# A change to a kernel

A Trainium2 kernel in raw Bass. Each change is traced through the code before it is run; then its result is given, and at the end why.

## The inputs

From the reference program:

~~~python
D_MODEL = 1024
BATCH = 1
SEQ = 1024
DEPTH = 1
CTX_LEN = 256
GRID_W = 64
N_MIXERS = 4
GROUP_WIDTH = D_MODEL // N_MIXERS
HEAD_DIM = 64
N_HEADS = GROUP_WIDTH // HEAD_DIM
CHUNK = 64
CONV_K = 3
GLA_GATE_RANK = 16
GLA_GATE_NORM = 16.0
RWKV_DECAY_RANK = 32
RWKV_A_RANK = 32
RWKV_G_RANK = 64
RWKV_GN_EPS = 64e-5
SSM_STATE = 128
SSM_GROUPS = 2
SSM_HPG = N_HEADS // SSM_GROUPS
SSM_XBC = GROUP_WIDTH + 2 * SSM_GROUPS * SSM_STATE
N_EXPERTS = 64
TOP_K = 8
EXPERT_DIM = 256
SHARED_DIM = 256
ROUTED_SCALE = 2.5
MOE_BLOCK = 128
RMS_EPS = 1e-6
IN_SPLITS = (
    GROUP_WIDTH, GROUP_WIDTH, GROUP_WIDTH, GROUP_WIDTH, GLA_GATE_RANK, GLA_GATE_RANK,
    GROUP_WIDTH, GROUP_WIDTH, GROUP_WIDTH, RWKV_DECAY_RANK, RWKV_DECAY_RANK, RWKV_A_RANK, RWKV_G_RANK,
    GROUP_WIDTH, SSM_XBC, N_HEADS, N_HEADS,
    3 * GROUP_WIDTH, GROUP_WIDTH, N_HEADS, N_HEADS, N_HEADS, N_HEADS,
)
IN_WIDTH = sum(IN_SPLITS)
kernel_name = "hymba_style_bidir_hybrid_moe_block"
~~~

The reference program's inputs, by name, type and shape:

~~~text
x: float32 [1, 1024, 1024]
c: float32 [1, 1024]
ctx: float32 [1, 256, 1024]
c_ctx: float32 [1024]
norm1_g: float32 [1, 1024]
norm2_g: float32 [1, 1024]
w_mod: float32 [1, 1024, 6144]
b_mod: float32 [1, 6144]
w_in: float32 [1, 1024, 4056]
w_out: float32 [1, 1024, 1024]
gla_gate_w2: float32 [1, 2, 16, 256]
gla_gate_b: float32 [1, 2, 256]
gla_norm_g: float32 [1, 256]
rwkv_w_w2: float32 [1, 2, 32, 256]
rwkv_w0: float32 [1, 2, 256]
rwkv_a_w2: float32 [1, 32, 256]
rwkv_a0: float32 [1, 256]
rwkv_g_w2: float32 [1, 64, 256]
rwkv_k_k: float32 [1, 256]
rwkv_k_a: float32 [1, 256]
rwkv_r_k: float32 [1, 4, 64]
rwkv_ln_g: float32 [1, 256]
rwkv_ln_b: float32 [1, 256]
ssm_conv_w: float32 [1, 3, 3, 768]
ssm_conv_b: float32 [1, 768]
ssm_A_log: float32 [1, 2, 4]
ssm_dt_bias: float32 [1, 2, 4]
ssm_D: float32 [1, 4]
ssm_norm_g: float32 [1, 256]
dn_conv_w: float32 [1, 3, 3, 768]
dn_A_log: float32 [1, 2, 4]
dn_dt_bias: float32 [1, 2, 4]
dn_norm_g: float32 [1, 256]
router_w: float32 [1, 1024, 64]
router_bias: float32 [1, 64]
exp_w_gate: float32 [1, 64, 1024, 256]
exp_w_up: float32 [1, 64, 1024, 256]
exp_w_down: float32 [1, 64, 256, 1024]
sh_w_gate: float32 [1, 1024, 256]
sh_w_up: float32 [1, 1024, 256]
sh_w_down: float32 [1, 256, 1024]
final_norm_g: float32 [1024]
~~~

## The kernel

This version passes the check below. Parts that the changes do not touch are left out, as marked.

~~~python
import concourse.bass as bass
from concourse import mybir
from contextlib import ExitStack
F32 = mybir.dt.float32
I32 = mybir.dt.int32
U32 = mybir.dt.uint32
ALU = mybir.AluOpType
ACT = mybir.ActivationFunctionType
AX = mybir.AxisListType
P = 128
D = 1024
KC = D // P
SEQ, CTX = 1024, 256
XT, CT = SEQ // P, CTX // P
NT = XT + CT
TOK = NT * P
GW = 256
NH, HD = 4, 64
GRID = 64
ROWS = SEQ // GRID
RMS_EPS = 1e-6
# ... lines 22 to 32 left out
B_R, B_WL, B_GL = 1056, 1824, 1920
# ... lines 34 to 36 left out
    def __init__(self, arena, at):
        self.arena, self.at = arena, at
# ... lines 39 to 42 left out
        view = self.arena[:, self.at:self.at + n]
# ... lines 44 to 57 left out
    def __init__(self, eng, sem):
        self.eng, self.sem, self.n, self.shift = eng, sem, 0, 0
# ... lines 60 to 72 left out
def over(ap, n):
    return ap.unsqueeze(2).to_broadcast([ap.shape[0], ap.shape[1], n])
def each(ap, n):
    return ap.unsqueeze(1).to_broadcast([ap.shape[0], n, ap.shape[1]])
def rsqrt(nc, chain, x, y, t):
    chain(nc.vector.tensor_scalar(t.bitcast(I32), x.bitcast(I32), 1, None, ALU.arith_shift_right))
    chain(nc.vector.tensor_scalar(y.bitcast(I32), t.bitcast(I32), -1.0, float(0x5f3759df), ALU.mult, ALU.add))
    for _ in range(3):
        chain(nc.vector.tensor_tensor(t, y, y, ALU.mult))
        chain(nc.vector.scalar_tensor_tensor(t, t, -0.5, x, ALU.mult, ALU.mult))
        chain(nc.vector.scalar_tensor_tensor(y, t, 1.5, y, ALU.add, ALU.mult))
class Phase:
    def __init__(self, nc):
        self.nc, self.held = nc, []
    def semaphore(self, name):
        self.held.append(self.nc.alloc_semaphore(name))
        return self.held[-1]
# ... lines 90 to 123 left out
    TT = nc.gpsimd.tensor_tensor
# ... lines 125 to 142 left out
    sem = lambda n: ctx.semaphore(n)
# ... lines 144 to 147 left out
    sq, xn_ready, turned, out = (sem("squares_summed"), sem("xn_ready"), sem("x_turned"),
                                 [sem("h_written_by_act"), sem("h_written_by_dve")])
    rows_done, rows_out, cols_done, cols_out, vch = (
        sem("mod_rows_done"), sem("mod_rows_out"), sem("mod_columns_turned"), sem("mod_columns_out"), sem("front_chain"))
    W = cr.take(2, KC, D)
    X = cr.take(NT, D)
# ... lines 154 to 157 left out
    ss, rs, ri, rt = (cr.take(NT) for _ in range(4))
    junk = k.hT[:, 0, 0:D]
    ps = k.ps
# ... lines 161 to 167 left out
        def _(pool):
            nc.gpsimd.memset(sc, 0.0).then_inc(zeroed, 1)
            constants(nc, k, pool, made, ident_made)
# ... lines 171 to 261 left out
    def __init__(self, nc, k, sem, slots, cr, sections, c, w_mod, bank):
        self.nc, self.k, self.slots, self.sections, self.c, self.bank = nc, k, slots, sections, c, k.ps[bank]
        self.view = w_mod[0].rearrange("(p c) (s n) -> s p c n", c=KC, s=6)
        self.sc, self.cc, self.R = cr.take(KC, 32), cr.take(KC), cr.take(512)
        self.zeroed, self.c_in, self.sc_rdy, self.used = (sem("mod_zeroed"), sem("condition_loaded"),
                                                          sem("condition_silu"), sem("mod_piece_used"))
        self.piece_in = [sem(f"mod_slot{n}_loaded") for n in range(len(slots))]
        self.rows_out = sem("mod_rows_out")
# ... lines 270 to 299 left out
    sem = lambda n: ctx.semaphore("gla_" + n)
# ... lines 301 to 305 left out
    O = W0.rearrange("p (d t) (s n) -> p d (t s) n", d=2, s=2)
    top = cr.at
# ... lines 308 to 310 left out
    S, SM, tmp, tmp2 = cr.take(2, 2, 2 * HD), cr.take(2, 2, HD), cr.take(2, 2, HD), cr.take(2, 2, HD)
    glT, W2 = cr.take(TOK), cr.take(2 * GW)
# ... lines 313 to 316 left out
    pad, next_in = sem("next_dt_w_padded"), sem("next_weights_loaded")
    view = w_in[0].rearrange("(p c) n -> p c n", c=KC)
    LOW = 3
    ROW = 32 * LOW
    wg_in, qk_in, vg_in, w2_in = (sem("low_w_loaded"), [sem(f"qk_w_{c}_loaded") for c in range(KC // 2)],
                                  sem("vg_w_loaded"), sem("gate_w_loaded"))
# ... lines 323 to 330 left out
    cum, exps, scaled, qk_turned, turned_out = (sem("cumulated"), sem("exps"), sem("scaled"), sem("qk_turned"),
                                                sem("qk_turned_out"))
    inner, inner_out = sem("inner_results"), sem("inner_results_out")
    score, update, masked, middle, state, result, result_out, vch = (sem("scores"), sem("updates"), sem("masked"),
                                                                     sem("middle_state"), sem("state"), sem("result"),
                                                                     sem("result_out"), sem("dve_chain"))
# ... lines 337 to 351 left out
        at = GW if (g == 0 and t < CT) else 0
# ... lines 353 to 376 left out
        def _(pool):
            nc.gpsimd.memset(CH, 0.0).then_inc(ch_zero, 1)
            pool.wait_ge(ch_zero, 1)
            nc.gpsimd.tensor_copy(CH[:, 2 * NT - 2:2 * NT], k.blk[64][:, 0:P:64]).then_inc(ch_made, 1)
            nc.gpsimd.memset(S[:, 0], 0.0).then_inc(s_zero, 1)
            pool.wait_ge(done, NPROD)
            nc.gpsimd.memset(next_dt[:, :, 2 * NH:32], 0.0).then_inc(pad, 1)
# ... lines 384 to 447 left out
            def turn(i, d):
                pe.wait_ge(scaled, 2 * i + d + 1)
                for n in range(4):
                    last = nc.tensor.transpose(pt[d][:, n * P:(n + 1) * P], QK[:, i % 2, d, n * P:(n + 1) * P],
                                               k.ident)
                last.then_inc(qk_turned, 1)
# ... lines 454 to 641 left out
    def __init__(self, nc, k, sem, left, gain, cr, mod, b_mod, norm2_g, y_dram):
        self.nc, self.k, self.gain, self.mod, self.b_mod, self.norm2_g, self.y_dram = (nc, k, gain, mod, b_mod,
                                                                                       norm2_g, y_dram)
        self.O, self.G = left
        self.ss, self.rs, self.rt = (cr.take(XT * NH) for _ in range(3))
        self.bcol, self.gcol, self.modc = cr.take(2, KC), cr.take(KC), cr.take(2, KC)
        self.silu, self.ready, self.written, self.turned, self.vec_in = (
            sem("gla_silu"), sem("gla_ready"), sem("gla_written"), sem("mod_columns"), sem("mod_vectors_loaded"))
# ... lines 650 to 653 left out
    def store(self, sp):
        sp.wait_ge(self.ready, 1)
        write_out(sp, self.O[:, 0], self.y_dram, 0, self.written)
# ... lines 657 to 660 left out
    def turn(self, pe, bank):
        pe.wait_ge(self.mod.rows_out, 1)
        for m in range(4):
            last = self.nc.tensor.transpose(bank[:, m * P:(m + 1) * P], self.mod.R[:, m * P:(m + 1) * P], self.k.ident)
        last.then_inc(self.turned, 1)
    def rows(self, dve, chain):
        nc, Y, SQ = self.nc, self.O[:, 0], self.O[:, 1]
# ... lines 668 to 689 left out
def mamba(nc, k, ctx, cr, w_in, conv_w, conv_b, a_log, dt_bias, d_skip, norm_g, y_dram, c, w_mod, b_mod, norm2_g,
          left, high, own, spare, ahead):
    sem = lambda n: ctx.semaphore("ssm_" + n)
# ... lines 693 to 696 left out
    top = cr.at
    cr = Carve(cr.arena, high)
    U = cr.take(6, TOK)
# ... lines 700 to 708 left out
    post = GatedPost(nc, k, sem, left, gla_gain, cr, mod, b_mod, norm2_g, y_dram)
    view = w_in[0].rearrange("(p c) n -> p c n", c=KC)
# ... lines 711 to 714 left out
    taps_turned, taps_out, acc, csilu, tr, t_out, cch = (
        sem("taps_turned"), sem("taps_out"), sem("conv_sum_done"), sem("conv_silu_done"), sem("tile_turned"),
        sem("tile_out"), sem("conv_chain"))
# ... lines 718 to 740 left out
        def _(pool):
            mod.zero(pool)
# ... lines 743 to 810 left out
            def gated(pair):
                act.wait_ge(acc, pair + 1)
                lo = CTX if pair == 2 else 0
                for ct in (2 * pair, 2 * pair + 1):
                    nc.scalar.activation(C[:, ct, lo:], C[:, ct, lo:], ACT.Silu, bias=WC[:, 54 + ct:55 + ct]).then_inc(
                        csilu, 1)
# ... lines 817 to 868 left out
    cr = Carve(cr.arena, top)
    O = cr.take(2, XT, GW)
    top = cr.at
# ... lines 872 to 875 left out
    S, tmp, tmp2 = cr.take(2, GW), cr.take(2, GW), cr.take(2, GW)
    next_gain, next_skip, next_ba, next_w = ahead
    next_pad, next_in = sem("next_ba_w_padded"), sem("next_weights_loaded")
    masks_summed, sums_out, exp_sums, x_scales = (sem("masks_summed"), sem("sums_out"), sem("exp_of_sums"),
                                                  sem("x_scales"))
    sums_done, caps, xe_ready, exps, mixed, outs, closed, s_zero, vch = (
        sem("sums_done"), sem("caps"), sem("xe_ready"), sem("exps"), sem("mixed"), sem("outs_done"),
        sem("closed"), sem("state_zeroed"), sem("dve_chain"))
# ... lines 884 to 902 left out
        def _(pool):
            nc.gpsimd.memset(next_ba[:, :, 16:32], 0.0).then_inc(next_pad, 1)
# ... lines 905 to 1040 left out
class SkipPost:
    def __init__(self, nc, k, sem, left, gain, skip, cr, mod, y_dram):
        self.nc, self.k, self.gain, self.skip, self.mod, self.y_dram = nc, k, gain, skip, mod, y_dram
        self.O, self.T, self.Z = left
        self.SEL = cr.take(2, P)
        self.ss, self.rs, self.rt = (cr.take(XT * 2) for _ in range(3))
        self.sel_zero, self.picks, self.spread, self.added = (sem("picks_zeroed"), sem("picks_made"),
                                                              sem("mod_gates_spread"), sem("mod_gates_added"))
        self.silu, self.skipped, self.ready, self.written = (sem("ssm_silu"), sem("ssm_inputs_read"), sem("ssm_ready"),
                                                             sem("ssm_written"))
# ... lines 1051 to 1057 left out
    def store(self, sp):
        sp.wait_ge(self.ready, 1)
        write_out(sp, self.O[:, 1], self.y_dram, 1, self.written)
# ... lines 1061 to 1068 left out
    def rows(self, dve, chain):
        nc, Y, SQ = self.nc, self.O[:, 1], self.O[:, 0]
# ... lines 1071 to 1090 left out
def half(n):
    return slice(HD * n, HD * n + HD)
# ... lines 1093 to 1097 left out
class Halves:
    def __init__(self, nc, k, cr):
        self.strict, self.causal = cr.take(2, HD), cr.take(2, HD)
        self.b16, self.l32, self.l64, self.ident = (cr.take(HD) for _ in range(4))
# ... lines 1102 to 1112 left out
class Solve:
# ... lines 1114 to 1119 left out
    def __init__(self, nc, sem, cr, consts, banks):
        self.nc, self.c, self.banks = nc, consts, banks
        self.N0, self.N32, self.N64, self.Y = (cr.take(2, 8, HD) for _ in range(4))
        self.M, self.N, self.X, self.T = (cr.take(8, HD) for _ in range(4))
        self.pe_s, self.act_s, self.dve_s = sem("inv_products"), sem("inv_act_copies"), sem("inv_dve_results")
        self.turned, self.begun = sem("inv_first_turned"), sem("inv_first_sum")
# ... lines 1126 to 1196 left out
    def vector(self, dve, what, p):
        Y = self.Y[:, p % 2]
        flat = lambda b: b.rearrange("p x j -> p (x j)")
        turn = lambda dst, src: self.nc.vector.transpose(flat(dst), flat(src))
# ... lines 1201 to 1204 left out
        if what == "turn":
            turn(self.M, self.N0[:, p % 2]).then_inc(self.turned, 1)
            dve.wait_ge(self.turned, p + 1)
            self.nc.vector.tensor_tensor(Y, self.M, each(self.c.ident, 8), ALU.add).then_inc(self.begun, 1)
        elif what in ("square", "fourth"):
            if what == "square":
                dve.wait_ge(self.begun, p + 1)
            for n in range(2):
                self.act_done(dve, p, f"{what}{n}")
                turn(self.M[:, 4 * n:4 * n + 4], self.N[:, 4 * n:4 * n + 4]).then_inc(self.dve_s, 1)
# ... lines 1215 to 1222 left out
        elif what == "t32":
            self.dve_done(dve, p, "y8")
            turn(self.X, Y).then_inc(self.dve_s, 1)
        elif what == "y32":
            add("y32")
            self.dve_done(dve, p, "y32")
            turn(self.X, Y).then_inc(self.dve_s, 1)
        elif what == "y64":
            add("y64")
def convolved(nc, chain, U, C, WC, cts, n_ct, lo):
    grid = lambda buf, ct: buf[:, ct, CTX:].rearrange("p (r c) -> p r c", c=GRID)
    for ct in cts:
        last = nc.vector.tensor_scalar(C[:, ct, lo:], U[:, ct, lo:], WC[:, 4 * n_ct + ct:4 * n_ct + ct + 1], None, ALU.mult)
    chain(last)
    for tap in (0, 1, 2, 3, 5, 6, 7, 8):
# ... lines 1238 to 1248 left out
                last = nc.vector.scalar_tensor_tensor(o, U[:, ct, a + dc:b + dc], w, o, ALU.mult, ALU.add)
        if tap < 8:
# ... lines 1251 to 1258 stand in the diff
    C, ZT = cr.take(6, TOK), cr.take(2, TOK)
    TKV = cr.take(NCH, 4, HD)
# ... lines 1261 to 1263 left out
    cr = Carve(cr.arena, high[0])
    U = cr.take(6, TOK)
    SQ = U
    BAT, ID4 = cr.take(TOK), cr.take(16)
    ssm_gain, ssm_skip, WBA, W = own
    cr = Carve(cr.arena, high[1])
# ... lines 1270 to 1275 left out
    mod = LateModulation(nc, k, sem, [spare.take(2, D) for _ in range(2)], cr, (2, 5), c, w_mod, 6)
    post = SkipPost(nc, k, sem, left, ssm_gain, ssm_skip, cr, mod, y_dram)
    view = w_in[0].rearrange("(p c) n -> p c n", c=KC)
# ... lines 1279 to 1281 left out
    taps_turned, taps_out, acc, silu, ach, vch = (sem("taps_turned"), sem("taps_out"), sem("conv_sum_done"),
                                                  sem("conv_silu_done"), sem("rates_act_chain"), sem("rates_chain"))
    sq, small, grams = sem("squares"), sem("gates_turned"), sem("norms_summed")
    raw, u_rdy, e_rdy, w_rdy, l_rdy, gc_rdy, cum, cum_out, cols, tr = (
# ... lines 1286 to 1294 left out
    with nc.Block() as block:
        @block.sync
        def _(sp):
            mod.condition(sp)
            sp.dma_start(WR[0:TAPS, :], conv_w.rearrange("a kh kw (ct p) -> (a kh kw ct) p", p=P)).then_inc(taps_in, 16)
            sp.dma_start(par[:, 0], dt_bias.rearrange("a d h -> a (d h)").to_broadcast([P, 2 * NH])).then_inc(par_in, 16)
            sp.dma_start(par[:, 1], a_log.rearrange("a d h -> a (d h)").to_broadcast([P, 2 * NH])).then_inc(par_in, 16)
            sp.wait_ge(post.skipped, 1)
# ... lines 1303 to 1308 left out
        def _(pool):
            mod.zero(pool)
            post.picked(pool)
        @block.tensor
        def _(pe):
# ... lines 1314 to 1329 left out
            def turns(kind, n):
# ... lines 1331 to 1340 left out
                for c in range(4):
                    for q in range(2):
                        for a in range(2):
                            r = half(a)
                            to = (c * 2 + q) * HD
# ... lines 1346 to 1412 left out
        def _(act):
            chain = Chain(act, ach)
            def leave(lo, hi):
                for p in range(lo, hi):
                    m, (a, w) = mains[p]
                    act.wait_ge(done, p + 1)
                    dst = U[:, m, a:a + w] if m < 6 else ZT[:, m - 6, a:a + w]
# ... lines 1420 to 1422 left out
            def gated(pair):
# ... lines 1424 to 1467 left out
        def _(dve):
# ... lines 1469 to 1531 left out
            for n in (1, 3, 5, 7, 9):
# ... lines 1533 to 1541 stand in the diff
    MC3 = cr.take(8, HD)
    S, t1, t2, RHS, UU, TQ = (cr.take(4, HD) for _ in range(6))
# ... lines 1544 to 1553 left out
    xs = [(d, u, q) for d in range(2) for u in range(2) for q in range(2)]
    x8 = lambda b: b.rearrange("p (x j) -> p x j", x=8)
# ... lines 1556 to 1561 stand in the diff
                if p >= 1:
                    pe.wait_ge(arg2, p)
# ... lines 1564 to 1726 left out
        def _(dve):
# ... lines 1728 to 1791 left out
            def inverse(what, p):
                if what == "turn":
                    dve.wait_ge(n_off, p + 1)
                inv.vector(dve, what, p)
            weave(PAIRS, DELTA_ORDER, inverse,
                  {"rows": gram_k, "grams": key_grams, "query rows": gram_q, "query grams": query_grams,
# ... lines 1798 to 1805 stand in the diff
            if not 0 <= p + shift < pairs:
                continue
# ... lines 1808 to 1812 left out
DELTA_ORDER = (("square", 0), ("against 0", -1), ("y2", 0), ("solve 0", -1), ("decay 0", -1), ("fourth", 0),
               ("rows", 1), ("result 0", -1), ("y4", 0), ("grams", 1), ("split", 1), ("values", 1),
               ("key terms", 2), ("query terms", 2), ("eighth", 0), ("query rows", 1), ("y8", 0),
               ("against 1", -1), ("t32", 0), ("solve 1", -1), ("decay 1", -1), ("y32", 0), ("result 1", -1), ("turn", 1),
               ("t64", 0), ("query grams", 1), ("y64", 0))
WIDE_ORDER = (("square", 0), ("prepare keys", 1), ("right 0", -1), ("y2", 0), ("prepare queries", 1), ("solve 0", -1),
# ... lines 1819 to 1873 stand in the diff
    free_later = cr.at
    SIG = cr.take(4, TOK)
    CUM = cr.take(4, TOK)
    W = [Carve(cr.arena, cr.at - 4 * TOK).take(KC, 384)]
    WGT = cr.take(TOK)
# ... lines 1879 to 1883 left out
    KZ, KB, TV = cr.take(2, TOK), cr.take(2, TOK), cr.take(NCH, 2, HD)
    top = cr.at
    aT = cr.take(TOK)
# ... lines 1887 to 1900 stand in the diff
        sem("product_done"), sem("product_out"), sem("logits_ready"), sem("sigmoids_out"), sem("squares"),
        sem("square_sums"), sem("norm_logs"), sem("prep_chain"), sem("eps_set"))
    kap, tr, tv_out, cums, decs = (sem("keys_scaled"), sem("v_turned"), sem("v_out"), sem("cumulated"),
# ... lines 1904 to 1907 left out
    mains = [(m, to, span) for m, to in enumerate((2, 3, 4, 5, 0, 1)) for span in (blocks if to >= 2 else late)]
    bank = lambda p: k.ps[(p + 3) % 4]
    K_DONE, V_DONE, GATED = 6, 12, 9
    SQUARES, NORMS, ROOTS, TURNS = 7, 9, 10, 12
# ... lines 1912 to 1919 stand in the diff
            sp.wait_ge(w_zero, 1)
            for d in range(2):
                sp.dma_start(W2[32 * d:32 * d + 32, d * GW:(d + 1) * GW], w_w2[0, d]).then_inc(w2_in, 16)
            for j in range(4):
                sp.dma_start(A2[32 * j:32 * j + 32, :], a_w2[0]).then_inc(a2_in, 16)
            for g in range(6):
                src = w0[0:1, g // 2] if g < 4 else a0
                sp.dma_start(bias[:, g:g + 1], src[0:1, (g % 2) * P:(g % 2 + 1) * P].rearrange("a p -> p a")).then_inc(
                    b_in, 16)
            sp.dma_start(W[1][:, :, 0:P], view[:, :, B_R + 640:B_R + 768]).then_inc(vr_in, 16)
            sp.dma_start(W[1][:, :, P:384], view[:, :, B_R:B_R + GW]).then_inc(vr_in, 16)
# ... lines 1931 to 1939 stand in the diff
                                     stop=(c == KC - 1))
                for c in range(KC):
                    j = slice(32 * (c % 4), 32 * (c % 4) + 32)
                    last = nc.tensor.matmul(k.ps[n][j, 0:w], WL[:, c, P:160], k.hT[:, c, a:a + w], start=(c < 4),
                                            stop=(c >= 4))
                last.then_inc(low_done, 1)
            def logits(n):
                if n == 0:
                    pe.wait_ge(w2_in, 32)
# ... lines 1949 to 1967 stand in the diff
                a, w = blocks[n % 3]
                nc.tensor.matmul(k.ps[4 + n % 4][:, 0:w], k.blk[64], SQ[:, n // 3, a:a + w], start=True,
                                 stop=True).then_inc(ss, 1)
            def turn_v(n):
# ... lines 1972 to 1984 left out
                last.then_inc(tr, 1)
            for p, (m, to, (a, w)) in enumerate(mains):
                if p == 1:
                    pe.wait_ge(a_out, 3)
                if m == 3:
                    pe.wait_ge(vr_in, 32)
                if p >= 4:
                    pe.wait_ge(out, p - 3)
                for c in range(KC):
                    if p == 0 and c % 2 == 0:
                        pe.wait_ge(kv_in[c // 2], 16)
                    last = nc.tensor.matmul(bank(p)[:, 0:w], W[m // 3][:, c, (m % 3) * P:(m % 3 + 1) * P],
                                            k.hT[:, c, a:a + w], start=(c == 0), stop=(c == KC - 1))
                last.then_inc(done, 1)
# ... lines 1999 to 2004 stand in the diff
                for n in (2 * (p - TURNS), 2 * (p - TURNS) + 1):
# ... lines 2006 to 2008 left out
        def _(act):
            for n, (a, w) in enumerate(blocks):
                act.wait_ge(low_done, n + 1)
                nc.scalar.activation(WGT[0:64, a:a + w], k.ps[4 + n][0:64, 0:w], ACT.Tanh).then_inc(tanh, 1)
            for n, (a, w) in enumerate(blocks):
                nc.scalar.activation(WGT[64:P, a:a + w], k.ps[4 + n][64:P, 0:w], ACT.Sigmoid).then_inc(gate_in, 1)
            act.wait_ge(b_in, 96)
            act.wait_ge(eps_set, 1)
            for p, (m, to, (a, w)) in enumerate(mains):
                act.wait_ge(done, p + 1)
                nc.scalar.copy(RKV[:, to, a:a + w], bank(p)[:, 0:w]).then_inc(out, 1)
                for n in (2 * p, 2 * p + 1):
                    if n < len(jobs):
# ... lines 2022 to 2028 stand in the diff
                    for q in range(2):
                        last = nc.scalar.activation(SQ[:, q], KZ[:, q], ACT.Square)
                    last.then_inc(sq, 1)
                for n in (2 * (p - ROOTS), 2 * (p - ROOTS) + 1):
                    if 0 <= n < 6:
                        ja, jw = blocks[n % 3]
                        act.wait_ge(ss, n + 1)
                        if n == 0:
                            act.wait_ge(ss, 2)
                        nc.scalar.activation(SQ[:, n // 3, ja:ja + jw], k.ps[4 + n % 4][:, 0:jw], ACT.Ln,
                                             bias=bias[:, 6:7]).then_inc(ln, 1)
                if p == ROOTS + 2:
                    act.wait_ge(ln, 6)
                    nc.scalar.activation(SQ, SQ, ACT.Exp, scale=-0.5).then_inc(ln, 1)
                for n in (2 * (p - TURNS - 1), 2 * (p - TURNS - 1) + 1):
                    if 0 <= n < 4:
                        act.wait_ge(tr, n + 1)
                        nc.scalar.copy(TV[:, 4 * n:4 * n + 4], k.ps[6 + n % 2][:, :].rearrange(
                            "p (c q j) -> p c q j", c=4, q=2)).then_inc(tv_out, 1)
            act.wait_ge(tr, 5)
# ... lines 2049 to 2055 left out
        def _(dve):
            chain = Chain(dve, vch)
# ... lines 2058 to 2063 stand in the diff
                    r = half(a)
                    nc.vector.tensor_copy(H.strict[r, d], k.strict[d][r, r])
# ... lines 2066 to 2068 left out
            for n, (a, w) in enumerate(blocks):
                dve.wait_ge(low_done, n + 1)
                nc.vector.tensor_copy(aT[:, a:a + w], k.ps[n][:, 0:w]).then_inc(a_out, 1)
            chain(nc.vector.memset(M01, 1.0))
# ... lines 2073 to 2078 stand in the diff
            last.then_inc(kap, 1)
            dve.wait_ge(kap, 1)
            dve.wait_ge(sig, len(jobs))
# ... lines 2082 to 2101 left out
    cr = Carve(cr.arena, top)
# ... lines 2103 to 2106 left out
    S, t1 = (lo.take(4, HD) for _ in range(2))
# ... lines 2108 to 2115 left out
    tk_ps, tb_ps, tk, tb, rs, rhs, us, uu, outs, moved, o_done, och = (
# ... lines 2117 to 2130 left out
    with nc.Block() as block:
        @block.tensor
        def _(pe):
# ... lines 2134 to 2140 left out
            def turned(bank, src):
# ... lines 2142 to 2252 left out
        def _(pool):
            def gram_k(p):
                if p >= 2:
                    inv.pe_done(pool, p - 2, "t64")
                pool.wait_ge(n_rdy, p + 1)
                TT = nc.gpsimd.tensor_tensor
                TT(inv.N0[:, p % 2], NF, each(H.b16, 8), ALU.mult)
                TT(inv.N32[:, p % 2], NF, each(H.l32, 8), ALU.mult)
                TT(inv.N64[:, p % 2], NF, each(H.l64, 8), ALU.mult).then_inc(n_off, 1)
            weave(PAIRS, WIDE_ORDER, None, {"gram zb": gram_k})
# ... lines 2263 to 2357 left out
    cr = Carve(cr.arena, free_later)
    SQ, ON = cr.take(2 * XT, 2, HD), cr.take(2 * XT, 2, HD)
    mu, ms, rs_, rt = (cr.take(2 * XT * 2) for _ in range(4))
    RK, YT = cr.take(2, SEQ), cr.take(2, SEQ)
    cr = Carve(cr.arena, top - 3 * 2 * TOK)
    GT, G2 = cr.take(2, SEQ), cr.take(GW)
    wo_in = sem("post_w_out_loaded")
    g2_in, normed, rk_rdy, gate, bonus, tr2, scaled, yr, written, pch = (
        sem("post_g2_loaded"), sem("post_normed"), sem("post_rk_ready"), sem("post_gate"),
        sem("post_bonus"), sem("post_turned"), sem("post_scaled"), sem("post_y_ready"), sem("post_written"),
        sem("post_chain"))
    g_out, b_used = sem("post_gate_out"), sem("post_bonus_added")
    fl = lambda b: b.rearrange("p c q j -> p (c q) j")
# ... lines 2371 to 2373 left out
        def _(sp):
            sp.dma_start(G2[64:P, :], g_w2[0]).then_inc(g2_in, 16)
            for c_ in range(KC):
                sp.dma_start(WO[:, c_], w_out[0, c_ * P:(c_ + 1) * P, :]).then_inc(wo_in, 16)
            for n in range(4):
                q, c = quarter(n)
                sp.wait_ge(yr, n + 1)
                sp.dma_start(yT_dram[q * P:(q + 1) * P, c], YT[:, q, c]).then_inc(written, 16)
            sp.wait_ge(wo_in, 16 * KC)
            sp.wait_ge(written, 64)
        @block.scalar
        def _(act):
            for n in range(4):
                q, c = quarter(n)
                act.wait_ge(gate, n + 1)
                nc.scalar.copy(GT[:, q, c], k.ps[n % 2][:, :]).then_inc(g_out, 1)
            for n in range(4):
                q, c = quarter(n)
                act.wait_ge(tr2, n + 1)
                nc.scalar.activation(YT[:, q, c], k.ps[4 + n % 2][:, :], ACT.Identity, bias=col[:, 4, q:q + 1],
                                     scale=col[:, 3, q:q + 1]).then_inc(scaled, 1)
# ... lines 2395 to 2448 left out
def mixed_out(nc, k, ctx, cr, x, W, y_dram, yT_dram, xn_dram, X1, HT):
    sem = lambda n: ctx.semaphore("mix_" + n)
    y_in, x_in = [sem("y_even"), sem("y_odd")], [sem("x_even"), sem("x_odd")]
    yt, mm, xt = sem("y_turned"), sem("product_done"), sem("xn_turned")
    ya, yd, x1, sq, xn, ha, hd, st, vch = (sem("yT_by_act"), sem("yT_by_dve"), sem("x1_ready"), sem("squares"),
                                           sem("xn_ready"), sem("h_by_act"), sem("h_by_dve"), [sem("xn_even_stored"), sem("xn_odd_stored")],
                                           sem("chain"))
    KY = KC - 4
# ... lines 2457 to 2459 left out
    Y, YT = cr.take(2, KY * P), cr.take(2, KY * P)
# ... lines 2461 to 2468 left out
            def rows(t):
                sp.dma_start(Y[:, t % 2, 0:KY * P], y_dram[t * P:(t + 1) * P, :]).then_inc(y_in[t % 2], 16)
# ... lines 2471 to 2490 left out
            def turn(t):
                pe.wait_ge(y_in[t % 2], 16 * (t // 2 + 1))
                if t >= 1:
                    pe.wait_ge(ya, t)
                    pe.wait_ge(yd, t)
                for c in range(KY):
                    last = nc.tensor.transpose(ps[c // 2][:, (c % 2) * P:(c % 2 + 1) * P],
                                               Y[:, t % 2, c * P:(c + 1) * P], k.ident)
                last.then_inc(yt, 1)
# ... lines 2500 to 2584 left out
def shared_and_route(nc, k, ctx, cr, HT, router_w, router_b, wg, wu, X1, base_dram, hid_dram, DST, WK, TAB, LAST,
# ... lines 2586 to 2603 left out
    M, W, RK, DS, R, SEL, RNK, TOT = (cr.take(XT, NE) for _ in range(8))
# ... lines 2605 to 2620 left out
        def _(pool):
            nc.gpsimd.iota(TK, [[P, XT]], base=0, channel_multiplier=1).then_inc(tok, 1)
            nc.gpsimd.iota(BI, [[P, NTAB]], base=0, channel_multiplier=1).then_inc(tok, 1)
            nc.gpsimd.iota(CI, [[1, P]], base=0, channel_multiplier=0).then_inc(tok, 1)
            nc.gpsimd.memset(IDX, 0).then_inc(cleared, 1)
            pool.wait_ge(tok, 3)
            nc.gpsimd.tensor_copy(TOK_F, TK).then_inc(ids, 1)
            nc.gpsimd.tensor_copy(COUNT, CI).then_inc(ids, 1)
# ... lines 2629 to 2709 left out
            def gated(n):
                f, a = n // 2, (n % 2) * 512
                dve.wait_ge(sil, n + 1)
                TT(HID[:, f, a:a + 512], SG[:, n % 2], ps[2 + 2 * (n % 2)][:, :], ALU.mult).then_inc(hid, 1)
# ... lines 2714 to 2810 left out
    def __init__(self, t, off):
        self.n = t * 2 + off if off else t * 2
        self.half = t + off // 2 if off // 2 else t
        self.q = off % 2
    @classmethod
    def at(cls, n):
        return cls(0, n)
def experts(nc, k, ctx, cr, wg, wu, wd, xn_dram, y_dram, TAB, END, IDX, base_dram, hid_dram, sh_down):
# ... lines 2819 to 2847 left out
    def rows(u):
        at = (u + 1) % SUB * BR
        return slice(at, at + BR)
# ... lines 2851 to 2866 left out
    with nc.Block() as block:
# ... lines 2868 to 2879 left out
            def at(i, n):
                return i * ROUND + n if n else i * ROUND
# ... lines 2882 to 2976 left out
            def turn(b, n=1):
                hold(pe, g_in[b.q], b.half * 16 + 16)
                if n:
                    hold(pe, xa, b.n)
                    hold(pe, xd, b.n)
                for c in range(KC):
                    last = nc.tensor.transpose(ps[c // 4][:, (c % 4) * P:(c % 4 + 1) * P], G[:, b.q, c::KC], k.ident)
                last.then_inc(turned, 1)
# ... lines 2985 to 3051 left out
        def _(act):
# ... lines 3053 to 3061 left out
            def store(b):
                hold(act, dn, b.n + 2)
                hold(act, st[b.q], b.half * 16 + 16)
                nc.scalar.copy(YB[:, b.q, 0:512], ps[6][:, :]).then_inc(ya, 1)
                hold(act, ya, b.n + 2)
                hold(act, yd, b.n + 2)
                act.dma_start(y_dram[bass.ds(b.n * P, P), :], YB[:, b.q]).then_inc(st[b.q], 16)
# ... lines 3069 to 3071 left out
            def low(b, n=1):
# ... lines 3073 to 3078 left out
            def high(b, slot, n=1):
# ... lines 3080 to 3109 left out
        def _(dve):
# ... lines 3111 to 3119 left out
            def gated(b):
                hold(dve, sil, b.n + 1)
                nc.vector.tensor_tensor(H[:, b.q], SG[:, b.q], ps[2 + b.q][:, ED:], ALU.mult).then_inc(hid, 1)
            def store(b):
                hold(dve, dn, b.n + 2)
                hold(dve, st[b.q], b.half * 16 + 16)
                nc.vector.tensor_copy(YB[:, b.q, 512:], ps[7][:, :]).then_inc(yd, 1)
            def low(b, n=1):
# ... lines 3128 to 3134 left out
            def high(b, slots, n=1):
# ... lines 3136 to 3169 left out
def combine(nc, k, ctx, late, arena, DST, WK, y_dram, final_g, out):
# ... lines 3171 to 3173 left out
    NB = 2 * TOPK
    BY_DVE = 4
    BY_PE = TOPK - BY_DVE
    g_in, gain_in = [sem(f"rows_{n}") for n in range(NB)], sem("gain")
    first = sem("first_row_weighted_by_act")
    used, diag, summed, added, vch = (sem("rows_used"), sem("diagonals"), sem("rows_summed_by_pe"),
                                      sem("sums_added"), sem("chain"))
    mix, sq, ready, st = sem("mixed"), sem("squares"), sem("ready"), [sem("even_stored"), sem("odd_stored")]
# ... lines 3182 to 3188 left out
    ss, rs, ri = (cr.take(XT) for _ in range(3))
    rt = cr.take(2)
    ps = k.ps
    with nc.Block() as block:
# ... lines 3193 to 3206 left out
        def _(sp):
            sp.dma_start(FG, final_g.rearrange("(a n) -> a n", a=1).to_broadcast([P, D])).then_inc(gain_in, 16)
            for t in range(XT):
                sp.wait_ge(ready, t + 1)
                sp.dma_start(out[0, t * P:(t + 1) * P, :], OUT[:, t % 2]).then_inc(st[t % 2], 16)
            for s in st:
                sp.wait_ge(s, 16 * (XT // 2))
# ... lines 3214 to 3259 left out
        def _(dve):
# ... lines 3261 to 3281 left out
            def normed(lo, hi):
# ... lines 3283 to 3286 left out
                for t in range(lo, hi):
                    if t >= 2:
                        dve.wait_ge(st[t % 2], 16 * (t // 2))
                    nc.vector.scalar_tensor_tensor(OUT[:, t % 2], X1[t], ri[:, t:t + 1], FG, ALU.mult,
                                                   ALU.mult).then_inc(ready, 1)
            dve.wait_ge(gain_in, 16)
# ... lines 3293 to 3300 left out
def block_kernel(nc, io, out):
    ctx = ExitStack()
    with ctx:
        k = Kernel()
        arena = ctx.enter_context(nc.sbuf_tensor("arena", [P, 52800], F32))
        k.ps = [ctx.enter_context(nc.psum_tensor(f"bank{n}", [P, 512], F32)) for n in range(8)]
        k.ps = [b[:, :] for b in k.ps]
        y_dram = nc.dram_tensor("mixed", (SEQ, 2 * GW), F32, kind="Internal").ap()
        yT_dram = nc.dram_tensor("mixed_turned", (2 * GW, SEQ), F32, kind="Internal").ap()
# ... lines 3310 to 3319 left out
        k.hT = cr.take(KC, TOK)
        free = cr.at
        at = lambda a: Carve(arena, a)
# ... lines 3323 to 3328 stand in the diff
        with Phase(nc) as c:
            left = gla(nc, k, c, at(free), io["w_in"], io["gla_gate_w2"], io["gla_gate_b"], io["gla_norm_g"], for_mamba)
        with Phase(nc) as c:
            left = mamba(nc, k, c, at(free), io["w_in"], io["ssm_conv_w"], io["ssm_conv_b"], io["ssm_A_log"],
                         io["ssm_dt_bias"], io["ssm_D"], io["ssm_norm_g"], y_dram, io["c"], io["w_mod"], io["b_mod"],
# ... lines 3334 to 3345 stand in the diff
        LAST = small.take(2 * NE).bitcast(I32)
        rest = small.at
        X1, HT = small.take(XT, D), small.take(KC, SEQ)
        xn_dram = nc.dram_tensor("normed_rows", (SEQ, D), F32, kind="Internal").ap()
        hid_dram = nc.dram_tensor("shared_hidden", (P, 2 * SEQ), F32, kind="Internal").ap()
        base_dram = nc.dram_tensor("rows_before_experts", (SEQ, D), F32, kind="Internal").ap()
# ... lines 3352 to 3382 left out
~~~

## The check

Each version is built for the chip and then run in the instruction-level simulator with its race detector on. The run must end, and the outputs must be finite and agree with the reference within bounds. A version can fail by a data race, a semaphore race, a deadlock, NaN or inf, wrong values, a read of memory that it has not written, or a refusal by the build. The simulator fills memory that was never written with NaN and refuses most reads of bytes that still belong to an earlier tile. The race detector takes semaphore waits and drains, with what follows from them, as order. Queue order serves between TensorE's matmuls and transposes, except in the row-tile case below; on another engine it does not order a compute instruction's write after an earlier compute instruction's read, whatever the distance. It also counts as data races, when nothing orders them, two engines on one PSUM bank and 32-partition quadrant, reads included; two matmuls from different row tiles of one tiling mode into one bank and quadrant; and two Pool instructions in which different Q7 cores both read or both write the same 16 partitions, the cores being counted from each operand's start partition. A wait on an engine's compute instruction covers its earlier compute instructions. Most reads of SBUF or PSUM bytes last written under another tensor's name are refused, padding included.

## Change 1, to the kernel above

~~~diff
--- before.py
+++ after.py
@@ -1251,8 +1251,8 @@
             chain(last)
     return last
 NCH = 2 * NT
-def deltanet(nc, k, ctx, cr, w_in, conv_w, a_log, dt_bias, norm_g, yT_dram, y_dram, c, w_mod, left, high, own,
-             spare):
+def deltanet(nc, k, ctx, cr, w_in, conv_w, a_log, dt_bias, y_dram, c, w_mod, left, high, own,
+             spare, O, GZ, next_low):
     sem = lambda n: ctx.semaphore("dn_" + n)
     hv = heads
     H = Halves(nc, k, cr)
@@ -1533,9 +1533,7 @@
                 dve.wait_ge(tr, n + 1)
                 nc.vector.tensor_copy(*turned_to(n)).then_inc(t_out[1], 1)
     cr = Carve(cr.arena, keep)
-    O = cr.take(2 * XT, 2, HD)
-    GZ = cr.take(2, SEQ)
-    top = cr.at
+    next_in = sem("next_weights_loaded")
     inv = Solve(nc, sem, cr, H, k.ps[0:3])
     AQ, KD, BV = (cr.take(3, 8, HD) for _ in range(3))
     MC, E, NF = (cr.take(8, HD) for _ in range(3))
@@ -1556,6 +1554,11 @@
     toks = lambda c: slice(c * HD, (c + 1) * HD)
     FIRST = CT
     with nc.Block() as block:
+        @block.sync
+        def _(sp):
+            for at, w, to in ((B_WL, 64, 0), (B_GL, 64, 64), (B_WL + 64, 32, 128)):
+                sp.dma_start(next_low[:, :, to:to + w], view[:, :, at:at + w]).then_inc(next_in, 16)
+            sp.wait_ge(next_in, 48)
         @block.tensor
         def _(pe):
             def rows(p):
@@ -1798,8 +1801,6 @@
                    "against 0": lambda p: against_state(p, 0), "against 1": lambda p: against_state(p, 1),
                    "decay 0": lambda p: decay(p, 0), "decay 1": lambda p: decay(p, 1),
                    "result 0": lambda p: result(p, 0), "result 1": lambda p: result(p, 1)})
-    cr = Carve(cr.arena, top)
-    turned_out(nc, k, ctx, cr, "dn", O, GZ, norm_g, yT_dram)
 def weave(pairs, order, inverse, stages):
     for p in range(-2, pairs + 1):
         for what, shift in order:
@@ -1819,55 +1820,54 @@
               ("fourth", 0), ("gram zb", 1), ("y4", 0), ("result 0", -1), ("gram zk", 1), ("eighth", 0), ("gram rb", 1),
               ("y8", 0), ("gram rk", 1), ("t32", 0), ("right 1", -1), ("y32", 0), ("solve 1", -1), ("turn k", 1),
               ("t64", 0), ("result 1", -1), ("turn b", 1), ("turn", 1), ("exps", 2), ("y64", 0))
-def turned_out(nc, k, ctx, cr, name, O, GZ, norm_g, yT_dram):
-    sem = lambda n: ctx.semaphore(name + "_post_" + n)
-    gain_in, ready, tr, yr, written, vch = (sem("gain_loaded"), sem("normed"), sem("turned"), sem("y_ready"),
-                                            sem("written"), sem("chain"))
-    gain = cr.take(2)
-    SQ, ON = cr.take(2 * XT, 2, HD), cr.take(2 * XT, 2, HD)
-    ss, rs, rt = (cr.take(2 * XT * 2) for _ in range(3))
-    YT = cr.take(2, SEQ)
-    fl = lambda b: b.rearrange("p c q j -> p (c q) j")
-    with nc.Block() as block:
-        @block.sync
-        def _(sp):
-            for q in range(2):
-                sp.dma_start(gain[:, q:q + 1], norm_g[0:1, q * P:(q + 1) * P].rearrange("a p -> p a")).then_inc(
-                    gain_in, 16)
-            for n in range(4):
-                q, h = n // 2, n % 2
-                sp.wait_ge(yr, n + 1)
-                sp.dma_start(yT_dram[q * P:(q + 1) * P, h * 512:(h + 1) * 512], YT[:, q, h * 512:(h + 1) * 512]).then_inc(
-                    written, 16)
-            sp.wait_ge(written, 64)
-        @block.tensor
-        def _(pe):
-            pe.wait_ge(ready, 1)
-            for n in range(4):
-                q, h = n // 2, n % 2
-                for c in range(8):
-                    for a in range(2):
-                        r = half(a)
-                        last = nc.tensor.matmul(k.ps[n][r, c * HD:(c + 1) * HD], ON[r, h * 8 + c, q], k.ident[r, r],
-                                                start=True, stop=True)
-                last.then_inc(tr, 1)
-        @block.vector
-        def _(dve):
-            chain = Chain(dve, vch)
-            TT = nc.vector.tensor_tensor
-            chain(TT(SQ, O, O, ALU.mult))
-            chain(nc.vector.tensor_reduce(ss, fl(SQ), AX.X, ALU.add))
-            chain(nc.vector.tensor_scalar(ss, ss, 1.0 / HD, RMS_EPS, ALU.mult, ALU.add))
-            rsqrt(nc, chain, ss, rs, rt)
-            TT(fl(ON), fl(O), over(rs, HD), ALU.mult).then_inc(ready, 1)
-            dve.wait_ge(gain_in, 32)
-            for n in range(4):
-                q, h = n // 2, n % 2
-                c = slice(h * 512, (h + 1) * 512)
-                dve.wait_ge(tr, n + 1)
-                nc.vector.scalar_tensor_tensor(YT[:, q, c], k.ps[n][:, :], gain[:, q:q + 1], GZ[:, q, c], ALU.mult,
-                                               ALU.mult).then_inc(yr, 1)
-def rwkv(nc, k, ctx, cr, low, w_in, w_w2, w0, a_w2, a0, g_w2, k_k, k_a, r_k, ln_g, ln_b, yT_dram, w_out, WO):
+class TurnedPost:
+    def __init__(self, nc, k, sem, O, GZ, room, cr, norm_g, yT_dram):
+        self.nc, self.k, self.O, self.GZ, self.norm_g, self.yT_dram = nc, k, O, GZ, norm_g, yT_dram
+        self.gain = cr.take(2)
+        self.ss, self.rs, self.rt = (cr.take(2 * XT * 2) for _ in range(3))
+        self.SQ = Carve(cr.arena, room).take(2 * XT, 2, HD)
+        self.YT = Carve(cr.arena, room).take(2, SEQ)
+        self.gain_in, self.ready, self.tr, self.yr, self.written = (
+            sem("dn_gain_loaded"), sem("dn_normed"), sem("dn_turned"), sem("dn_y_ready"), sem("dn_written"))
+    def gains(self, sp):
+        for q in range(2):
+            sp.dma_start(self.gain[:, q:q + 1], self.norm_g[0:1, q * P:(q + 1) * P].rearrange("a p -> p a")).then_inc(
+                self.gain_in, 16)
+    def store(self, sp):
+        for n in range(4):
+            q, c = n // 2, slice((n % 2) * 512, (n % 2 + 1) * 512)
+            sp.wait_ge(self.yr, n + 1)
+            sp.dma_start(self.yT_dram[q * P:(q + 1) * P, c], self.YT[:, q, c]).then_inc(self.written, 16)
+        sp.wait_ge(self.written, 64)
+    def rows(self, dve, chain):
+        nc, O, SQ = self.nc, self.O, self.SQ
+        fl = lambda b: b.rearrange("p c q j -> p (c q) j")
+        chain(nc.vector.tensor_tensor(SQ, O, O, ALU.mult))
+        chain(nc.vector.tensor_reduce(self.ss, fl(SQ), AX.X, ALU.add))
+        chain(nc.vector.tensor_scalar(self.ss, self.ss, 1.0 / HD, RMS_EPS, ALU.mult, ALU.add))
+        rsqrt(nc, chain, self.ss, self.rs, self.rt)
+        nc.vector.tensor_tensor(fl(O), fl(O), over(self.rs, HD), ALU.mult).then_inc(self.ready, 1)
+    def turn(self, pe, n, bank):
+        if n == 0:
+            pe.wait_ge(self.ready, 1)
+        else:
+            pe.wait_ge(self.yr, n)
+        q, h = n // 2, n % 2
+        for c in range(8):
+            for a in range(2):
+                r = half(a)
+                last = self.nc.tensor.matmul(bank[r, c * HD:(c + 1) * HD], self.O[r, h * 8 + c, q], self.k.ident[r, r],
+                                             start=True, stop=True)
+        last.then_inc(self.tr, 1)
+    def gated(self, dve, n, bank):
+        if n == 0:
+            dve.wait_ge(self.gain_in, 32)
+        q, c = n // 2, slice((n % 2) * 512, (n % 2 + 1) * 512)
+        dve.wait_ge(self.tr, n + 1)
+        self.nc.vector.scalar_tensor_tensor(self.YT[:, q, c], bank, self.gain[:, q:q + 1], self.GZ[:, q, c], ALU.mult,
+                                            ALU.mult).then_inc(self.yr, 1)
+def rwkv(nc, k, ctx, cr, low, w_in, w_w2, w0, a_w2, a0, g_w2, k_k, k_a, r_k, ln_g, ln_b, yT_dram, w_out, WO, left,
+         dn_norm_g, dn_yT_dram):
     sem = lambda n: ctx.semaphore("rwkv_" + n)
     DECAY = -(2.718281828459045 ** -0.5)
     RKV = cr.take(6, TOK)
@@ -1887,14 +1887,16 @@
     W.append(cr.take(KC, 384))
     M01 = cr.take(TOK)
     WL = M01.rearrange("p (c n) -> p c n", c=KC)
-    W2, A2 = cr.take(2 * GW), cr.take(GW)
     SQ = cr.take(2, TOK)
+    scratch = Carve(cr.arena, free_later + 4 * TOK + KC * 384)
+    W2, A2 = scratch.take(2 * GW), scratch.take(GW)
+    post = TurnedPost(nc, k, sem, *left, free_later - 6 * TOK, scratch, dn_norm_g, dn_yT_dram)
     R, K, V = RKV[:, 0:2], RKV[:, 2:4], RKV[:, 4:6]
     lo = Carve(cr.arena, low)
     O = lo.take(2 * XT, 2, HD)
     view = w_in[0].rearrange("(p c) n -> p c n", c=KC)
-    wl_in, kv_in, vr_in, w_zero, w2_in, a2_in, v_in, b_in = (
-        sem("low_w_loaded"), [sem(f"kv_w_{c}_loaded") for c in range(KC // 2)], sem("vr_w_loaded"),
+    kv_in, vr_in, w_zero, w2_in, a2_in, v_in, b_in = (
+        [sem(f"kv_w_{c}_loaded") for c in range(KC // 2)], sem("vr_w_loaded"),
         sem("w2_zeroed"), sem("w2_loaded"), sem("a2_loaded"), sem("vectors_loaded"), sem("biases_loaded"))
     low_done, a_out, tanh, gate_in = sem("low_rank_done"), sem("a_low_out"), sem("w_low_out"), sem("g_low_out")
     done, out, mm, sig, sq, ss, ln, vch, eps_set = (
@@ -1912,8 +1914,6 @@
     with nc.Block() as block:
         @block.sync
         def _(sp):
-            for at, w, to in ((B_WL, 64, 0), (B_GL, 64, 64), (B_WL + 64, 32, 128)):
-                sp.dma_start(WL[:, :, to:to + w], view[:, :, at:at + w]).then_inc(wl_in, 16)
             for c in range(KC // 2):
                 cs = slice(2 * c, 2 * c + 2)
                 sp.dma_start(W[0][:, cs], view[:, cs, B_R + GW:B_R + GW + 384]).then_inc(kv_in[c], 16)
@@ -1931,9 +1931,10 @@
             for n, v in enumerate((k_k, k_a, r_k.rearrange("a h d -> a (h d)"), ln_g, ln_b)):
                 for q in range(2):
                     sp.dma_start(col[:, n, q:q + 1], v[0:1, q * P:(q + 1) * P].rearrange("a p -> p a")).then_inc(v_in, 16)
+            post.gains(sp)
+            post.store(sp)
         @block.tensor
         def _(pe):
-            pe.wait_ge(wl_in, 48)
             for n, (a, w) in enumerate(blocks):
                 for c in range(KC):
                     nc.tensor.matmul(k.ps[4 + n][:, 0:w], WL[:, c, 0:P], k.hT[:, c, a:a + w], start=(c == 0),
@@ -1949,19 +1950,20 @@
                     pe.wait_ge(a2_in, 64)
                     pe.wait_ge(tanh, 3)
                     pe.wait_ge(gate_in, 3)
-                if n >= 4:
-                    pe.wait_ge(sig, n - 3)
+                if n >= 3:
+                    pe.wait_ge(sig, n - 2)
                 (g, b), (a, w) = jobs[n], blocks[jobs[n][1]]
                 if g < 4:
-                    ins = nc.tensor.matmul(k.ps[4 + n % 4][:, 0:w], W2[0:64, g * P:(g + 1) * P], WGT[0:64, a:a + w],
+                    ins = nc.tensor.matmul(k.ps[4 + n % 3][:, 0:w], W2[0:64, g * P:(g + 1) * P], WGT[0:64, a:a + w],
                                            start=True, stop=True)
                 else:
-                    ins = nc.tensor.matmul(k.ps[4 + n % 4][:, 0:w], A2[:, (g - 4) * P:(g - 3) * P], aT[:, a:a + w],
+                    ins = nc.tensor.matmul(k.ps[4 + n % 3][:, 0:w], A2[:, (g - 4) * P:(g - 3) * P], aT[:, a:a + w],
                                            start=True, stop=True)
                 ins.then_inc(mm, 1)
             def key_sums(n):
                 if n == 0:
                     pe.wait_ge(sig, len(jobs))
+                    pe.wait_ge(post.yr, 4)
                     pe.wait_ge(sq, 1)
                 if n >= 4:
                     pe.wait_ge(ln, n - 3)
@@ -1999,6 +2001,8 @@
                 for n in (2 * p, 2 * p + 1):
                     if n < len(jobs):
                         logits(n)
+                if p < 4:
+                    post.turn(pe, p, k.ps[7])
                 for n in (2 * (p - NORMS), 2 * (p - NORMS) + 1):
                     if 0 <= n < 6:
                         key_sums(n)
@@ -2022,7 +2026,7 @@
                         (g, b), (ja, jw) = jobs[n], blocks[jobs[n][1]]
                         act.wait_ge(mm, n + 1)
                         dst = SIG[:, g, ja:ja + jw] if g < 4 else KB[:, g - 4, ja:ja + jw]
-                        nc.scalar.activation(dst, k.ps[4 + n % 4][:, 0:jw], ACT.Sigmoid,
+                        nc.scalar.activation(dst, k.ps[4 + n % 3][:, 0:jw], ACT.Sigmoid,
                                              bias=bias[:, g:g + 1]).then_inc(sig, 1)
                 if p == SQUARES:
                     act.wait_ge(kap, 1)
@@ -2058,6 +2062,7 @@
             TT, TS, STT = nc.vector.tensor_tensor, nc.vector.tensor_scalar, nc.vector.scalar_tensor_tensor
             nc.vector.memset(W2[0:64, :], 0.0).then_inc(w_zero, 1)
             nc.vector.memset(bias[:, 6:7], 1e-6).then_inc(eps_set, 1)
+            post.rows(dve, chain)
             H.build(nc, k, chain)
             for d in range(2):
                 for a in range(2):
@@ -2073,6 +2078,8 @@
             chain(nc.vector.memset(M01[:, ::HD], 0.0))
             dve.wait_ge(v_in, 160)
             chain(TS(col[:, 5], col[:, 1], -1.0, 1.0, ALU.mult, ALU.add))
+            for n in range(4):
+                post.gated(dve, n, k.ps[7])
             dve.wait_ge(out, K_DONE)
             for q in range(2):
                 last = TS(KZ[:, q], K[:, q], col[:, 0, q:q + 1], None, ALU.mult)
@@ -3323,6 +3330,7 @@
         with Phase(nc) as c:
             front(nc, k, c, at(free), io["x"], io["ctx"], io["c"], io["c_ctx"], io["w_mod"], io["b_mod"],
                   io["norm1_g"])
+        dn_left = at(48704).take(2 * XT, 2, HD), at(50752).take(2, SEQ)
         for_mamba = at(45700).take(GW), at(46008).take(KC, 32), [at(46264).take(KC, 384), at(49336).take(KC, 384)]
         for_deltanet = (at(52310).take(GW), at(52566).take(NH), at(43504).take(KC, 32),
                         [at(43760).take(KC, 384), at(46832).take(KC, 384)])
@@ -3334,12 +3342,13 @@
                          io["norm2_g"], left, 34960, for_mamba, at(25664), for_deltanet)
         with Phase(nc) as c:
             deltanet(nc, k, c, at(free), io["w_in"], io["dn_conv_w"], io["dn_A_log"], io["dn_dt_bias"],
-                     io["dn_norm_g"], yT_dram[GW:], y_dram, io["c"], io["w_mod"], left, (34528, 49904), for_deltanet, at(23616))
+                     y_dram, io["c"], io["w_mod"], left, (34528, 49904), for_deltanet, at(23616),
+                     *dn_left, at(47395).take(KC, 160))
         WO = at(44000).take(KC, D)
         with Phase(nc) as c:
             rwkv(nc, k, c, at(free), keep, io["w_in"], io["rwkv_w_w2"], io["rwkv_w0"], io["rwkv_a_w2"], io["rwkv_a0"],
                  io["rwkv_g_w2"], io["rwkv_k_k"], io["rwkv_k_a"], io["rwkv_r_k"], io["rwkv_ln_g"], io["rwkv_ln_b"],
-                 yT_dram[0:GW], io["w_out"], WO)
+                 yT_dram[0:GW], io["w_out"], WO, dn_left, io["dn_norm_g"], yT_dram[GW:])
         small = Carve(arena, keep)
         DST, WK = small.take(XT, TOPK).bitcast(I32), small.take(XT, TOPK)
         TAB, IDX = small.take(3 * NTAB * P).bitcast(I32), small.take(P).bitcast(I32)
~~~

### Trace

1. The hunks in order.
- `deltanet` loses `norm_g, yT_dram` and gains `O, GZ, next_low`.
- `O` and `GZ` are no longer carved after `keep`; a semaphore `next_in` appears.
- Its main block gains a sync program that loads `next_low`, three DMAs.
- The call of `turned_out` goes.
- `turned_out` becomes the class `TurnedPost`, with in-place normalising of `O` and one bank passed in.
- `rwkv` moves `W2, A2` to `scratch`, builds `post` with `room = free_later - 6 * TOK`, and drops `wl_in`.
- The loads of `WL` and the `pe.wait_ge(wl_in, 48)` go; `post.gains` and `post.store` end the sync program.
- `logits` uses banks 4 to 6; `key_sums` gains `pe.wait_ge(post.yr, 4)`; `post.turn` uses bank 7 for p < 4; ACT reads `4 + n % 3`.
- DVE runs `post.rows` early and `post.gated` before the keys.
- `block_kernel` places `dn_left` at 48704 and 50752 and `next_low` at 47395, and changes both calls.

2. Signatures. The `deltanet` call ends `at(23616), *dn_left, at(47395).take(KC, 160)`, which fills `spare, O, GZ, next_low`. The `rwkv` call adds `dn_left, io["dn_norm_g"], yT_dram[GW:]` for `left, dn_norm_g, dn_yT_dram`. `TurnedPost(nc, k, sem, *left, free_later - 6 * TOK, scratch, ...)` fills `O, GZ, room, cr, norm_g, yT_dram`. All match.

3. Space. `O` is 2·8·2·64 = 2048 floats, 48704 to 50752. `GZ` is 2·1024 = 2048, 50752 to 52800, exactly the arena's end. In bytes that is 211200 per partition, and the arena itself does not grow. `next_low` is 8·160 = 1280 floats, 47395 to 48675, the size of `M01`. Whether `M01` lies at 47395 depends on lines 1879 to 1883, which are left out.

4. The removed `wl_in`. Who now orders the `WL` reads? `sp.wait_ge(next_in, 48)` covers all three 16-count DMAs inside the deltanet block, before the next block begins. The one semaphore is waited only at its total, 48, so no partial count can meet it.

5. `scratch`. With F = `free_later`, `SIG` is F to F+5120, `CUM` F+5120 to F+10240, and `W[0]` F+5120 to F+8192. `scratch` starts at F+8192 and takes 512 + 256 + 2 + 96 = 866 floats of the 2048 left in `CUM`. Can a later DVE write to `CUM` meet reads of it? The reads of `W2` and `A2` end before `dve.wait_ge(sig, len(jobs))` passes. DVE's own reads of `gain` end before `dve.wait_ge(kap, 1)`, whose increment follows them. Both are covered by printed waits.

6. Banks. The low-rank products use banks 4 to 6 and 0 to 2. `logits(0)` waits `tanh` 3 and `gate_in` 3 before reusing 4 to 6. `logits(3)` reuses bank 4 after `sig` 1; the last, n = 17, waits `sig` 15, which freed bank 6. Bank 7: `turn(n)` waits `yr` n, so DVE has read the previous contents. `key_sums(3)` is the next user, behind `yr` 4. `turn` writes half 0 from rows 0 to 63 and half 1 from rows 64 to 127, each into its own partitions and thus its own quadrants. No conflict there.

7. Progress. `turn(0)` needs `ready`, which DVE gives early from `rows` without waiting for PE. `turn(1)` needs `yr` 1, which needs `tr` 1, `gain_in` 32, `low_done` and `v_in`. All of these come from issued work, and sync issues `gains` before `store` blocks. At p = 9, `key_sums(0)` waits `yr` 4, which follows from the turns at p = 0 to 3. No cycle appears.

8. `SQ` of `rwkv`. If `M01` ends at 48675, `SQ` covers 48675 to 51235, over `O` and part of `GZ`. Does ACT's `Square` overwrite them while they are read? It follows `act.wait_ge(kap, 1)`; `kap` is raised by DVE after all four `gated`, and those waited for `tr` 4, the last PE read of `O`. Closed by that wait.

9. `room`. `RKV = cr.take(6, TOK)` is line 1873 and `free_later = cr.at` is line 1874, so `free_later - 6 * TOK` is the start of `RKV`. The post's `SQ` and `YT` both occupy `RKV` floats 0 to 2048. The slot `RKV[:, 0]` is 0 to 1280 and `RKV[:, 1]` is 1280 to 2560. `YT` after `SQ` on DVE is ordered by the chain that follows the reduce.

10. Who writes slots 0 and 1 next? `enumerate((2, 3, 4, 5, 0, 1))` gives 12 products for slots 2 to 5, p = 0 to 11, consistent with `V_DONE` = 12. From p = 12 ACT runs `nc.scalar.copy(RKV[:, to, a:a + w], bank(p)[:, 0:w])` with `to` 0, then 1. The whole x range is needed there, so slot 0 from column 256 (floats 256 to 1280) and slot 1 from 1536 to 2560 are written at least, overlapping both halves of `YT`.

11. Who reads `YT` then? `store` issues `sp.dma_start(self.yT_dram[q * P:(q + 1) * P, c], self.YT[:, q, c])` after `yr` n+1. Its completion is `written`, and only sync waits on it: `sp.wait_ge(self.written, 64)`, at the end of sync's program. Does ACT get that order some other way? Before its copy at p = 12 it waits `done` 13. PE before that waited `out` 9, `yr` 4 and `ln`, none following from the DMA. `yr` 4 orders DVE's write of `YT`, and lets the DMA start, but says nothing of its end. The left-out lines of `turn_v` are unchanged code and predate `written`. The Trainium skill's DMA page says the completion semaphore is the ordering a kernel author has; here it reaches neither ACT nor PE. In the old code `YT` had its own block and its end waited for the store.

12. So the DMA's read of `YT` and ACT's write of the R slots are unordered, though several products lie between them in time. The detector goes by waits, so distance does not help. Steps 2 to 8 found no earlier fault in the printed lines; positions resting on left-out lines are not counted. The forecast is a data race between the `YT` store and the copies into `RKV[:, 0]` and `RKV[:, 1]`.

Verdict before the run: it fails with a data race (chance of passing: 6 in 100).

### Result

The version failed with a data race.

~~~text
RaceCondition: Single-core race (core 0)
WRITE(arena) without proper synchronization with prior op READ(arena) that updates rwkv_dn_written to 16, but this WRITE only waited on rwkv_dn_written >= 0 since its last clear or decrement (304 increments before that are not counted). The prior op is SDMA packets on HWDGE queue of SP (qSPDynamicHW) engines 0,1,2,3,4,5,6,7,8,9,10,11,12,13,14,15 (#126 on engine 0).
Prior Instruction I-8903 :  SP DMACopy wait:S[rwkv_dn_y_ready]>=1 out=[dt.float32@mixed_turned_set+262144:[[1024, 128], [1, 512]]] in=[dt.float32@arena_set+15424:[[52800, 128], [1, 512]]] queue=qSPDynamicHW mode=Copy oob_is_err=True cce_op=AluOpType.bypass single_packet=False ant_dge_precooked=True  update:S[rwkv_dn_written]+=16
Current Instruction I-9396 : ACT TensorCopy wait:S[rwkv_product_done]>=13 out=[dt.float32@arena_set+15680:[[52800, 128], [1, 512]]] in=[dt.float32@bank3_set:[[512, 128], [1, 512]]]  update:S[rwkv_product_out]++1
~~~

## Trying a fix

Steps 10 to 12 found it. I-8903 is the first `YT` store, updating `rwkv_dn_written`, arena offset 15424; I-9396 is ACT's copy behind `rwkv_product_done` 13, offset 15680, column 256 of `RKV[:, 0]`. The repair owes ACT the full 64 of `post.written` before that copy.

~~~diff
--- before.py
+++ after.py
@@ -2021,4 +2021,6 @@
             for p, (m, to, (a, w)) in enumerate(mains):
                 act.wait_ge(done, p + 1)
+                if p == V_DONE:
+                    act.wait_ge(post.written, 64)
                 nc.scalar.copy(RKV[:, to, a:a + w], bank(p)[:, 0:w]).then_inc(out, 1)
                 for n in (2 * p, 2 * p + 1):
~~~

`V_DONE` is 12, the first product with `to` 0, so every later copy into slots 0 and 1 follows all four stores, whose increments total 64. The wait cannot close a cycle: the stores need `yr` 4, which rests on turns at p = 0 to 3 and on loads already issued. What remains is a second fault, hidden by the first, in bank or space reuse resting on left-out lines. Chance of passing: 88 in 100.

The patched version passed the check.

The pass confirms that ACT lacked only this order in the simulator; the patched version was not run on a chip. The patch cures the fault and keeps the whole change. It gives up the overlap of the stores with ACT's copies from p = 12 on. The same wait on PE before product 12 would also serve, through `done` 13, but would hold the matmuls too; it was not tried.

## Why change 1 failed

The deciding rule is the check's: between a DMA and a compute engine, semaphore waits and drains, with what follows from them, are the order. The Trainium skill's DMA page says that only the full completion count means that all of a DMA's data has landed. Before the change, `YT` had its own block, whose sync program ended in `sp.wait_ge(written, 64)`.

A chip could store R values in place of `YT` if the DMA ran late; eleven products, p = 2 to 12, come between `yr` 1 and that copy, so the harm is possible rather than certain.

The trace in hindsight. The forecast of the trace was right. Steps 9 to 12 decided it and hold. Recounted: `scratch` 512 + 256 + 2 + 96 = 866 of 2048; n = 17 on bank 6 behind `sig` 15; `out` 9 at p = 12. Steps 3, 5 and 8 lean on left-out lines for the place of `M01` and for uses of `CUM`; the patched version keeps the same layout and passes, which settles those doubts for the simulator. The second fault that the try's forecast allowed for did not appear.

To carry over. When a DMA source buffer moves from a block of its own into space that a compute engine rewrites in the same block, check that the rewriting is ordered after the DMA's completion, for instance by the rewriting engine's own wait for the full count or through another engine that waited for it; a semaphore saying the source is ready orders only the start of the read.
